# A change to a kernel

A Trainium2 kernel in raw Bass. Each change is traced through the code before it is run; then its result is given, and at the end why.

## The inputs

From the reference program:

~~~python
D_MODEL = 1024
BATCH = 1
SEQ = 1024
DEPTH = 1
GRID_W = 64
CTX_LEN = 256
HEAD_DIM = 64
W_SC = D_MODEL // 4
W_NA = D_MODEL // 2
NA_HEADS = W_NA // HEAD_DIM
W_CF = D_MODEL // 4
D_MIX = W_SC + W_NA + W_CF
SC_K = 3
CF_K = 31
NA_ROWS = 8
NA_COLS = 16
NORM_EPS = 1e-6
LN_EPS = 1e-5
PROJ_SIZES = [W_SC] * 4 + [W_NA] * 4 + [W_CF] * 3
PROJ_SPLITS = [int(s) for s in np.cumsum(PROJ_SIZES)[:-1]]
D_PROJ = int(sum(PROJ_SIZES))
_first_inputs = first_inputs
_narrow_inputs = first_inputs
A_HEADS = 4
A_HEAD_DIM = 64
A_WIDTH = A_HEADS * A_HEAD_DIM
IDX_HEADS = 4
IDX_DIM = 64
TOPK_MAX = 256
B_GROUPS = 4
B_WIDTH = 256
B_GROUP_DIM = B_WIDTH // B_GROUPS
CHUNK = 128
C_HEADS = 4
C_HEAD_DIM = 32
C_V_DIM = 2 * C_HEAD_DIM
C_WIDTH = C_HEADS * C_V_DIM
N_BRANCH = 3
D_FF = 4 * D_MODEL
Q_BLOCK = 128
EPS = 1e-6
NEG = -1e30
N_IN = sum(IN_SIZES)
_first_inputs_2 = second_inputs
_narrow_inputs_2 = second_inputs
BRANCH_WIDTH = 512
ATTN_HEADS = 8
ATTN_KV_HEADS = 2
WINDOW = 128
def setup_inputs(seed=0):
    out = dict(first_inputs(seed))
    for name, value in second_inputs(seed + 1).items():
        if name != "x":
            out[name + "_2"] = value
    for name, value in third_inputs(seed + 2).items():
        if name != "x":
            out[name + "_3"] = value
    return out
def setup_inputs(seed=0):
    import zlib
    import numpy as np
    out = dict(_drawn_inputs(seed))
    spreads = {}
    factors = {'ctx': 8.0, 'c_ctx': 8.0, 'diff_lambda_2': 26.744, 'attn_sinks_3': 6.074, 'ssd_D_3': 7.962}
    for name, (base, spread) in spreads.items():
        noise = np.random.default_rng([zlib.crc32(name.encode()), seed]).standard_normal(out[name].shape)
        drawn = base * np.exp(spread * noise) if base else spread * noise
        out[name] = __import__('jax').numpy.asarray(drawn.astype(out[name].dtype))
    for name, factor in factors.items():
        out[name] = (out[name] * factor).astype(out[name].dtype)
    return out
~~~

## The kernel

This version passes the check below. Parts that the changes do not touch are left out, as marked.

~~~python
from contextlib import ExitStack
import numpy as np
import concourse.bass as bass
from concourse import mybir
ALU = mybir.AluOpType
ACT = mybir.ActivationFunctionType
F32 = mybir.dt.float32
I32 = mybir.dt.int32
F32R = mybir.dt.float32r
AX = mybir.AxisListType.X
NEG = -1.0e30
D = 1024
S = 1024
NT = 8
KT = 8
class Engine:
    def __init__(self, eng, sem, chain):
        self.eng, self.sem, self.chain = eng, sem, chain
        self.count = 0
        self.seen = {}
    def wait(self, *tokens):
        for sem, value in tokens:
            if self.seen.get(sem.num, 0) < value:
                self.eng.wait_ge(sem, value)
                self.seen[sem.num] = value
    def last(self):
        return (self.sem, self.count)
    def __call__(self, issue, *tokens):
        if self.chain and self.count:
            self.wait(self.last())
        self.wait(*tokens)
        issue(self.eng).then_inc(self.sem, 1)
        self.count += 1
        return (self.sem, self.count)
class Ring:
    def __init__(self, bufs):
        self.bufs, self.at = bufs, 0
        self.free = [() for _ in bufs]
    def get(self):
        i = next(j % len(self.bufs) for j in range(self.at, self.at + len(self.bufs))
                 if self.free[j % len(self.bufs)] is not None)
        self.at = (i + 1) % len(self.bufs)
        free, self.free[i] = self.free[i], None
        return i, self.bufs[i], free
class Prog:
    def __init__(self, nc, ctx):
        self.nc, self.ctx = nc, ctx
        self.T = Engine(nc.tensor, self.sem("s_pe"), False)
        self.V = Engine(nc.vector, self.sem("s_dve"), True)
        self.A = Engine(nc.scalar, self.sem("s_act"), True)
        self.G = Engine(nc.gpsimd, self.sem("s_pool"), True)
        self.seen_sync = {}
        self.n = 0
        self.flip = 0
        self.marks = []
        self.npe = 0
    def sem(self, name):
        return self.ctx.enter_context(self.nc.semaphore(name))
    def sb(self, ctx, shape, dt=F32):
        self.n += 1
        return ctx.enter_context(self.nc.sbuf_tensor(f"t{self.n}", shape, dt))
    def ps(self, name, shape):
        return self.ctx.enter_context(self.nc.psum_tensor(name, shape, F32))
    def sync_wait(self, *tokens):
        for sem, value in tokens:
            if self.seen_sync.get(sem.num, 0) < value:
                self.nc.sync.wait_ge(sem, value)
                self.seen_sync[sem.num] = value
    def load(self, out, src, *tokens, sem=None, before=0):
        self.sync_wait(*tokens)
        if sem is None:
            self.n += 1
            sem = self.sem(f"d{self.n}")
        self.nc.sync.dma_start(out, src).then_inc(sem, 16)
        return (sem, before + 16)
    def mm(self, out, pairs, *tokens, start=True, stop=True):
        self.T.wait(*tokens)
        n = len(pairs)
        for i, (a, b) in enumerate(pairs):
            ins = self.nc.tensor.matmul(out, a, b, start=start and i == 0, stop=stop and i == n - 1,
                                        skip_group_check=True)
        ins.then_inc(self.T.sem, 1)
        self.T.count += 1
        return self.T.last()
    def all_last(self):
        return [e.last() for e in (self.T, self.V, self.A, self.G) if e.count]
    def barrier(self):
        toks = self.all_last()
        for e in (self.T, self.V, self.A, self.G):
            e.wait(*toks)
        self.sync_wait(*toks)
        return toks
    def copy(self, out, in_, *tokens):
        self.flip ^= 1
        if self.flip:
            return self.V(lambda e: e.tensor_copy(out, in_), *tokens)
        return self.A(lambda e: e.activation(out, in_, ACT.Copy), *tokens)
def setup(p):
    nc, ctx = p.nc, p.ctx
    p.wbuf = [p.sb(ctx, [128, 8, 256]) for _ in range(4)]
    p.wring = Ring(p.wbuf)
    p.wsem = [p.sem(f"w{i}") for i in range(4)]
    p.wval = [0] * 4
    p.gring = Ring([p.ps(f"pg{i}", [128, 512]) for i in range(3)])
    p.sring = Ring([p.ps(f"pss{i}", [128, 1024]) for i in range(2)])
    p.po = p.ps("po", [128, 512])
    p.po_free = ()
    p.ident = p.sb(ctx, [128, 128])
    p.ones = p.sb(ctx, [128, 128])
    t = p.G(lambda e: e.memset(p.ident[:, :], 0.0))
    p.G(lambda e: e.affine_select(out=p.ident[:, :], in_=p.ident[:, :], compare_op=ALU.not_equal, fill=1.0,
                                  base=0, pattern=[[-1, 128]], channel_multiplier=1), t)
    p.t_const = p.G(lambda e: e.memset(p.ones[:, :], 1.0))
    p.xt = p.sb(ctx, [128, NT, D])
    p.hT = p.sb(ctx, [128, KT, S])
    p.xd = nc.dram_tensor("x_between", (S, D), F32, kind="Internal").ap()
    p.sm = p.sb(ctx, [128, 64])
def weights(p, src, kt, cols):
    i, buf, free = p.wring.get()
    dst = buf[:, :, :].rearrange("p k c -> p (k c)")[:, 0:kt * cols].rearrange("p (k c) -> p k c", k=kt)
    tok = p.load(dst, src.rearrange("(k p) c -> p k c", p=128), *free, sem=p.wsem[i], before=p.wval[i])
    p.wval[i] += 16
    return i, dst, tok
def norm_to_T(p, ctx, src, n, dest, scale, bias, eps, ready, xn):
    A, V, G = p.A, p.V, p.G
    ss, rs = p.sm[:, 0:n], p.sm[:, 8:8 + n]
    for t in range(n):
        tq = A(lambda e: e.activation(xn[:, t % 2, :], src[:, t, :], ACT.Square, accum_out=ss[:, t:t + 1]), *ready[t])
    t1 = V(lambda e: e.tensor_scalar(rs, ss, 1.0 / D, eps, ALU.mult, ALU.add), tq)
    t1 = A(lambda e: e.activation(rs, rs, ACT.Sqrt), t1)
    t1 = V(lambda e: e.reciprocal(rs, rs), t1)
    free = [(tq,), (tq,)]
    toks = []
# ... lines 134 to 157 left out
                                                     ALU.mult, ALU.add), tt)
            p.gring.free[i] = (te,)
            done.append(te)
        free[t % 2] = (tt,)
        toks += done
    return toks[-2:]
def proj_T(p, w, wtok, hT, htoks, ncol, ntok, evac, kt=KT):
    for c in range(ncol // 128):
        for h in range(max(1, ntok // 512)):
            m = min(512, ntok)
            i, bank, fr = p.gring.get()
            o = bank[:, 0:m]
            tt = p.mm(o, [(w[:, k, c * 128:c * 128 + 128], hT[:, k, h * 512:h * 512 + m]) for k in range(kt)],
                      wtok, *htoks, *fr)
            p.gring.free[i] = evac(c, h, o, tt)
    return tt
def proj_N(p, w, wtok, hT, htoks, ncol, ntile, evac, kt=KT):
    for t in range(ntile):
        i, bank, fr = p.gring.get()
        o = bank[:, 0:ncol]
        tt = p.mm(o, [(hT[:, k, t * 128:t * 128 + 128], w[:, k, 0:ncol]) for k in range(kt)], wtok, *htoks, *fr)
        p.gring.free[i] = evac(t, o, tt)
    return tt
def to_T(p, blocks, dest, *tokens):
    i, bank, fr = p.gring.get()
    p.T.wait(*tokens, *fr)
    for n, b in enumerate(blocks):
        tt = p.T(lambda e: e.transpose(bank[:, n * 128:n * 128 + 128], b, p.ident[:, :]))
    te = p.copy(dest, bank[:, 0:len(blocks) * 128].rearrange("p (k c) -> p k c", c=128), tt)
    p.gring.free[i] = (te,)
    return te
def bcast(p, buf, src):
    return p.load(buf, src.partition_broadcast(128))
R0 = 0.9
V_CAT = ("b_ada 24", "norm_g 8", "conv_sc 6", "conv_cf 62", "conv_cf_b 2", "ln_cf_g 2", "ln_cf_b 2", "c 8", "c_ctx 8",
         "attn_norm_g_2 8", "mlp_norm_g_2 8", "norm_g_3 8", "gla_b_gate_3 2", "ssd_conv_w_3 32", "ssd_conv_b_3 8", "idx_g 1", "idx_b 1")
def vec_offsets():
    off, at = {}, 0
    for v in V_CAT:
        n, c = v.split()
        off[n] = (at, int(c))
        at += int(c)
    return off, at
def block1(p, a, vec, tvec):
    nc, T, V, A, G = p.nc, p.T, p.V, p.A, p.G
    hT, xt = p.hT, p.xt
    with ExitStack() as c1:
        qT = p.sb(c1, [128, 4, S])
        kT = p.sb(c1, [128, 4, S])
        vv = p.sb(c1, [128, NT, 512])
        gg = p.sb(c1, [128, NT, 512])
        aT = p.sb(c1, [128, 2, S])
        cT = p.sb(c1, [128, 2, S])
        kcT = p.sb(c1, [128, 4, 256])
        vc = p.sb(c1, [128, 2, 512])
        modT = p.sb(c1, [128, 16, 2])
        ab = p.sb(c1, [128, 4, 8])
        gate = p.sb(c1, [128, D])
        t1024 = p.sb(c1, [128, 2, 1024])
        t512b = p.sb(c1, [128, 1024])
        t512 = [t512b[:, q:q + 512] for q in (0, 512)]
        with ExitStack() as c2:
            cs = p.sb(c2, [128, 16])
            junk = t512b[:, :]
            hcT = aT[:, :, :].rearrange("p a b -> p (a b)").rearrange("p (k c) -> p k c", k=KT)
            csb = cT[:, 0, :].rearrange("p (k c) -> p k c", k=KT)
            tx = [(p.load(xt[:, t, :], a["x"][0, t * 128:t * 128 + 128, :]),) for t in range(NT)]
# ... lines 225 to 238 left out
            for i in range(8):
                norms.tile(*tx[i])
# ... lines 241 to 246 left out
            for t in range(2):
                norms_c.tile(*ctx_t[t])
# ... lines 249 to 275 left out
            def wsec(col):
                return weights(p, a["w_in"][0, :, col:col + 256], KT, 256)
            for ch in range(2):
                wi, w, wt = wsec(1024 + ch * 256)
                def ev(c, h, o, tt):
                    d = qT[:, ch * 2 + c, h * 512:h * 512 + 512]
                    if h:
                        return (V(lambda e: e.tensor_scalar(d, o, 0.125, None, ALU.mult), tt),)
                    return (A(lambda e: e.activation(d, o, ACT.Copy, scale=0.125), tt),)
# ... lines 285 to 287 left out
                def ev(c, h, o, tt):
                    return (p.copy(kT[:, ch * 2 + c, h * 512:h * 512 + 512], o, tt),)
                def ev2(c, h, o, tt):
                    return (p.copy(kcT[:, ch * 2 + c, :], o, tt),)
# ... lines 292 to 297 left out
                def ev(t, o, tt):
                    return (p.copy(vv[:, t, ch * 256:ch * 256 + 256], o, tt),)
                def ev2(t, o, tt):
                    return (p.copy(vc[:, t, ch * 256:ch * 256 + 256], o, tt),)
# ... lines 302 to 305 left out
                def ev(t, o, tt):
                    return (A(lambda e: e.activation(gg[:, t, ch * 256:ch * 256 + 256], o, ACT.Silu), tt),)
                p.wring.free[wi] = (proj_N(p, w, wt, hT, th, 256, NT, ev),)
            t_c2 = p.all_last()
        with ExitStack() as c2:
# ... lines 311 to 320 left out
            def scores_of(n):
# ... lines 322 to 342 left out
                P_ = pb[n % 2]
# ... lines 344 to 347 left out
            def window_of(j):
                return min(max(2 * j - 4, 0), 8), min(max(2 * j - 3, 0), 8) + 8
            def attention():
# ... lines 351 to 353 left out
                for n in range(64):
# ... lines 355 to 358 left out
                    P_, PT = pb[n % 2], pt[n % 2]
# ... lines 360 to 391 left out
                    if h == 7:
                        V(lambda e: e.reciprocal(rc[:, :], sums[:, 8 * (j % 2):8 * (j % 2) + 8]), te)
                        o3 = osb[:, :].rearrange("p (h c) -> p h c", c=64)
                        to = V(lambda e: e.tensor_tensor(o3, p.po[:, :].rearrange("p (h c) -> p h c", c=64),
# ... lines 396 to 431 left out
            def branches():
                yield from gates_of_x()
                def half(x, c, h):
                    return x[:, c, h * 512:h * 512 + 512]
# ... lines 436 to 447 left out
                def silu_mul(dst):
                    def ev(c, h, o, tt):
                        b = t512[h]
                        ta = A(lambda e: e.activation(b[:, :], o, ACT.Silu), tt, *tf[h])
                        tf[h] = (V(lambda e: e.tensor_tensor(half(dst, c, h), half(dst, c, h), b[:, :], ALU.mult), ta),)
                        return (ta,)
                    return ev
                yield from section(3072, lambda c, h, o, tt: (
                    A(lambda e: e.activation(half(u, c, h), o, ACT.Copy), tt, tcv),))
                def sig(c, h, o, tt):
                    b = t512[h]
                    ta = A(lambda e: e.activation(b[:, :], o, ACT.Sigmoid), tt, *tf[h])
                    tf[h] = (V(lambda e: e.tensor_tensor(half(u, c, h), half(u, c, h), b[:, :], ALU.mult), ta),)
                    return (ta,)
# ... lines 462 to 464 left out
                def taps():
                    for c in range(2):
                        V(lambda e: e.tensor_scalar(cT[:, c, :], u[:, c, :], w[:, 15, c:c + 1], bc[:, c:c + 1],
                                                    ALU.mult, ALU.add))
                        for k in range(31):
                            s = k - 15
                            if s == 0:
                                continue
                            lo, hi = max(0, -s), min(S, S - s)
                            V(lambda e: e.scalar_tensor_tensor(cT[:, c, lo:hi], u[:, c, lo + s:hi + s],
                                                               w[:, k, c:c + 1], cT[:, c, lo:hi], ALU.mult, ALU.add))
                            yield
                def gates():
                    yield from section(256, lambda c, h, o, tt: (
                        V(lambda e: e.tensor_tensor(half(aT, c, h), half(aT, c, h), o, ALU.mult), tt),))
                    yield from section(768, silu_mul(aT))
                yield from both(taps(), gates(), 1.0)
                tcv = V.last()
                for h in range(2):
# ... lines 484 to 496 left out
                    ta = A(lambda e: e.activation(b[:, :], b[:, :], ACT.Sqrt), tv)
                    tv = V(lambda e: e.reciprocal(b[:, :], b[:, :]), ta)
                    for c in range(2):
                        tv = V(lambda e: e.tensor_tensor(half(cT, c, h), half(cT, c, h), b[:, :], ALU.mult))
# ... lines 501 to 507 left out
                yield from section(3584, silu_mul(cT))
            merge(attention(), branches(), R0)
            t_fin = p.all_last()
        with ExitStack() as c2:
# ... lines 512 to 520 left out
            def cat(k):
                return aT[:, k, :] if k < 2 else qT[:, k - 2, :] if k < 6 else cT[:, k - 6, :]
            for ch in range(4):
                wi, w, wt = ahead[ch]
                g = gate[:, ch * 256:ch * 256 + 256]
                for t in range(NT):
# ... lines 527 to 534 left out
                    if ch == 3:
                        norms.tile(tv)
                p.wring.free[wi] = (tt,)
            return norms.finish()
class Norms:
    def __init__(self, p, last_g, g, t_g, junk, bufs, dest, tokens=(), x=None):
        self.p, self.last_g, self.g, self.t_g, self.junk, self.dest = p, last_g, g, t_g, junk, dest
        self.x = p.xt if x is None else x
        self.ring = Ring(bufs)
        self.ring.free = [tuple(tokens) for _ in bufs]
        self.tokens = tuple(tokens)
        self.at, self.live, self.done, self.stored = 0, [], [], []
    def rms(self, src, c, *tokens):
        p = self.p
        q = p.sm[:, c:c + 1]
        ta = p.A(lambda e: e.activation(self.junk, src, ACT.Square, accum_out=q), *tokens, *self.tokens)
        return q, rsqrt_mean(p, q, q, D, 1e-6, ta)
    def steps(self, t, *tokens):
        p = self.p
        src = self.x[:, t, :]
        if self.last_g is not None:
            q, tq = self.rms(src, t, *tokens)
            yield
# ... lines 558 to 586 left out
    def go_on(self):
        self.live = [g for g in self.live if next(g, 1) is None]
    def tile(self, *tokens):
        self.go_on()
        g = self.steps(self.at, *tokens)
        self.at += 1
        next(g)
        self.live.append(g)
    def finish(self):
        while self.live:
            self.go_on()
        return self.done
def both(a, b, ratio):
    live = True
    owed = 0.0
    while live:
        live = next(a, 0) is None
        owed += ratio
        while owed >= 1.0:
            owed -= 1.0
            next(b, 0)
            yield
    yield from b
def merge(a, b, ratio):
    for _ in both(a, b, ratio):
        pass
def host_vec(inp):
    rows = []
    for v in V_CAT:
        n, c = v.split()
        rows.append(np.asarray(inp[n]).reshape(int(c), 128))
    return np.ascontiguousarray(np.concatenate(rows, 0).T)
def host_tb(rpb):
    rpb = np.asarray(rpb)[0]
    out = np.full((128, 8, 16, 64), np.float32(NEG), np.float32)
    for half in range(2):
        for q in range(64):
            cs = min(max(q - 8, 0), 48)
            out[half * 64 + q, :, half:half + 15, cs:cs + 16] = rpb[:, :, cs - q + 15:cs - q + 31]
    return out
LAMBDA_INIT = 0.2
R1, R2 = 2.5, 2.0
def consts2(p):
    p.tri = p.sb(p.ctx, [128, 128])
    p.half = p.sb(p.ctx, [128, 32])
    t = p.G(lambda e: e.memset(p.tri[:, :], 0.0))
    t = p.G(lambda e: e.affine_select(out=p.tri[:, :], in_=p.tri[:, :], compare_op=ALU.is_ge, fill=NEG,
                                      base=0, pattern=[[-1, 128]], channel_multiplier=1), t)
    p.t_const = p.G(lambda e: e.memset(p.half[:, :], -0.5))
def rsqrt_mean(p, out, sums, n, eps, *tokens):
    p.G(lambda e: e.tensor_scalar(out, sums, 1.0 / n, eps, ALU.mult, ALU.add), *tokens)
    return p.G(lambda e: e.tensor_tensor(out, out, p.half[:, 0:out.shape[1]], ALU.pow))
def pv_turn(p, P_, nblk, ptring, tok):
    parts = []
    for g in range(0, nblk, 4):
        m = min(4, nblk - g)
        i, bank, fr = p.gring.get()
        p.T.wait(tok, *fr)
        for b in range(m):
            tr = p.T(lambda e: e.transpose(bank[:, b * 128:b * 128 + 128], P_[:, (g + b) * 128:(g + b) * 128 + 128],
                                           p.ident[:, :]))
        pi, PT, pfr = ptring.get()
        tc = p.copy(PT[:, 0:m, :], bank[:, 0:m * 128].rearrange("p (k c) -> p k c", c=128), tr, *pfr)
        p.gring.free[i] = (tc,)
        parts.append((pi, PT, m, tc))
    return parts, tr
def pv_sum(p, parts, values, out, ptring, *tokens):
    g = 0
    for n, (pi, PT, m, tc) in enumerate(parts):
        tt = p.mm(out, [(PT[:, b, :], values(g + b)) for b in range(m)], tc, *tokens,
                  start=n == 0, stop=n == len(parts) - 1)
        ptring.free[pi] = (tt,)
        g += m
    return tt
def sec_T(p, src, hT, htoks, cols, evac, kt=KT):
    wi, w, wt = weights(p, src, kt, cols)
    for c in range((cols + 127) // 128):
        n = min(128, cols - c * 128)
        for h in range(2):
            i, bank, fr = p.gring.get()
            for k in range(kt):
                tt = p.mm(bank[0:n, :], [(w[:, k, c * 128:c * 128 + n], hT[:, k, h * 512:h * 512 + 512])],
                          wt, *htoks, *fr, start=k == 0, stop=k == kt - 1)
                if k < kt - 1:
                    yield
            p.gring.free[i] = evac(c, h, bank[0:n, :], tt)
            if c * 128 + 128 >= cols and h == 1:
                p.wring.free[wi] = (tt,)
            yield
def sec_N(p, src, hT, htoks, cols, evac, kt=KT):
    wi, w, wt = weights(p, src, kt, cols)
    for t in range(NT):
        i, bank, fr = p.gring.get()
        for k in range(0, kt, 2):
            tt = p.mm(bank[:, 0:cols], [(hT[:, j, t * 128:t * 128 + 128], w[:, j, :]) for j in (k, k + 1)],
                      wt, *htoks, *fr, start=k == 0, stop=k == kt - 2)
            if k < kt - 2:
                yield
        p.gring.free[i] = evac(t, bank[:, 0:cols], tt)
        if t == NT - 1:
            p.wring.free[wi] = (tt,)
        yield
def copy_T(p, dst, scale=None):
    def ev(c, h, o, tt):
        d = dst[0:o.shape[0], c, h * 512:h * 512 + 512]
        if scale is None:
            return (p.copy(d, o, tt),)
        return (p.A(lambda e: e.activation(d, o, ACT.Copy, scale=scale), tt),)
    return ev
def copy_N(p, dst):
    return lambda t, o, tt: (p.copy(dst[:, t, 0:o.shape[1]], o, tt),)
def run(g):
    for _ in g:
        pass
def merged(p, mT, win, col0, br, ybr, wbr, kt, hT, ready, bufs, first):
    V, A, G = p.V, p.A, p.G
# ... lines 703 to 735 left out
def out_weights(p, src, n=4):
    return [weights(p, src[:, ch * 256:ch * 256 + 256], KT, 256) for ch in range(n)]
# ... lines 738 to 751 left out
def spill(p, *tokens):
    return p.load(p.xd.rearrange("(t p) d -> p t d", p=128), p.xt[:, :, :], *tokens)
def swap(p, *tokens):
    p.xt, p.hT = p.hT, p.xt
    return [(p.load(p.xt[:, t, :], p.xd[t * 128:t * 128 + 128, :], *tokens),) for t in range(NT)]
def block2(p, a, vec, th):
    nc, T, V, A, G = p.nc, p.T, p.V, p.A, p.G
# ... lines 759 to 761 left out
    with ExitStack() as c1:
        aqT, iqT, cqT, ckT, ybT = [p.sb(c1, [128, 2, S]) for _ in range(5)]
        with ExitStack() as c2:
# ... lines 765 to 778 left out
            m8, rms4, mx, lam = sm[:, 32:40], sm[:, 40:44], sm[:, 44:52], sm[:, 64:66]
            s1, s2, rat, amx, asum = [p.sb(c2, [128, 8]) for _ in range(5)]
            kst = sm[:, 80:128].rearrange("p (t s) -> p t s", s=6)
            kmv = sm[:, 128:144].rearrange("p (t s) -> p t s", s=2)
            vst = sm[:, 144:192].rearrange("p (t s) -> p t s", s=6)
            vmv = sm[:, 192:208].rearrange("p (t s) -> p t s", s=2)
            bs = sm[:, 208:212]
            rinv = sm[:, 212:216]
            rms1 = sm[:, 216:220]
            wsT, dl, sg_g, sg_b, gsub = [p.sb(c2, s) for s in ([128, 4, 128], [128, 128], [128, 256], [128, 256],
# ... lines 789 to 810 left out
            def ev(t, o, tt):
                tv = V(lambda e: e.tensor_copy(kn[:, t, 0:64], o[:, 0:64]), tt)
                tv = V(lambda e: e.tensor_scalar(iw[:, t, :], o[:, 64:68], 0.5, None, ALU.mult))
                V(lambda e: e.bn_stats(kst[:, t, :], kn[:, t, 0:64]))
                V(lambda e: e.bn_aggr(kmv[:, t, :], kst[:, t, :]))
                return (tv,)
# ... lines 817 to 870 left out
            def scores(q, k, nk, sp, *tokens):
                for k0 in range(0, nk, 512):
                    m = min(512, nk - k0)
                    tt = p.mm(sp[:, k0:k0 + m], [(q, k[:, k0:k0 + m])], *tokens)
                return tt
            def diff_scores(n):
# ... lines 877 to 879 left out
                P = []
# ... lines 881 to 898 left out
            def diff():
# ... lines 900 to 902 left out
                for n in range(4 * NT):
# ... lines 904 to 906 left out
                    r = rat[:, n % 4:n % 4 + 1]
                    V(lambda e: e.reciprocal(r, s2[:, n % 8:n % 8 + 1]), te)
                    V(lambda e: e.tensor_scalar(r, r, s1[:, n % 8:n % 8 + 1], lam[:, 0:1], ALU.mult, ALU.mult))
                    tv = V(lambda e: e.scalar_tensor_tensor(p1[:, 0:nk], p2[:, 0:nk], r, p1[:, 0:nk],
# ... lines 911 to 924 left out
                    o3 = osb[:, :].rearrange("p (h c) -> p h c", c=64)
                    V(lambda e: e.reciprocal(rinv, s1[:, 4 * (i % 2):4 * (i % 2) + 4]))
                    tv = V(lambda e: e.tensor_tensor(o3, p.po[:, 0:256].rearrange("p (h c) -> p h c", c=64),
                                                     rinv.unsqueeze(2).broadcast_to([128, 4, 64]), ALU.mult),
                           tt, *t_o)
                    p.po_free = (tv,)
# ... lines 931 to 974 left out
            def attend_scores(n):
# ... lines 976 to 979 left out
                tt = scores(aqT[b:b + 64, h // 2, i * 128:i * 128 + 128], akT3[b:b + 64, h // 2, :], nk, sp,
                            *t_a, *fr)
                if i < 2:
                    dg = sp[:, nk - 128:nk]
                    V(lambda e: e.tensor_tensor(dg, dg, p.tri[:, :], ALU.add), tt)
                else:
                    V(lambda e: e.scalar_tensor_tensor(sp[:, 0:nk], notsel[:, off[i]:off[i] + nk], NEG,
                                                       sp[:, 0:nk], ALU.mult, ALU.add), tt)
                m = amx[:, n % 8:n % 8 + 1]
                tv = V(lambda e: e.tensor_reduce(m, sp[:, 0:nk], AX, ALU.max, negate=True))
                pi, pb, pfr = P1.get()
                te = A(lambda e: e.activation(pb[:, 0:nk], sp[:, 0:nk], ACT.Exp, bias=m,
                                              accum_out=asum[:, n % 8:n % 8 + 1]), tv, *pfr)
                p.sring.free[si] = (te,)
                return pi, pb, te
            def attend():
                t_o = ()
                ahead = [attend_scores(0), attend_scores(1)]
                yield
                for n in range(4 * NT):
                    i, h = n // 4, n % 4
                    pi, pb, te = ahead.pop(0)
                    parts, tr = pv_turn(p, pb, i + 1, pt, te)
                    P1.free[pi] = (tr,)
                    yield
                    if n + 2 < 4 * NT:
                        ahead.append(attend_scores(n + 2))
                        yield
                    tt = pv_sum(p, parts, lambda b: av[:, b, h * 64:h * 64 + 64], p.po[:, h * 64:h * 64 + 64], pt,
                                *p.po_free)
                    yield
                    if h < 3:
                        continue
                    V(lambda e: e.reciprocal(rinv, asum[:, 4 * (i % 2):4 * (i % 2) + 4]))
                    o3 = osb[:, :].rearrange("p (h c) -> p h c", c=64)
                    tv = V(lambda e: e.tensor_tensor(o3, p.po[:, 0:256].rearrange("p (h c) -> p h c", c=64),
                                                     rinv.unsqueeze(2).broadcast_to([128, 4, 64]), ALU.mult), tt, *t_o)
                    p.po_free = (tv,)
                    yield
                    to_T(p, [osb[:, b * 128:b * 128 + 128] for b in range(2)], aqT[:, :, i * 128:i * 128 + 128], tv)
                    t_o = (T.last(),)
                    yield
            wb = [a["w_branch_a_2"][0], a["w_branch_b_2"][0], a["w_branch_c_2"][0]]
            def branch(br, y, first):
                return merged(p, mT, win, 2372, br, lambda k: y[:, k, :], wb[br], 2, hT, (), gs, first)
            def filler():
                yield from sgu()
                tz = (V.last(), A.last(), T.last())
                for e in (T, V, A):
                    e.wait(*tz)
                yield from sec_T(p, win[:, 0:256], hT, th, 256, copy_T(p, aqT, 0.125))
                yield from sec_T(p, win[:, 256:512], hT, th, 256, copy_T(p, akT3))
                yield from sec_N(p, win[:, 512:768], hT, th, 256, copy_N(p, av))
                t_a.extend((V.last(), A.last()))
                T.wait(*tz)
                V.wait(t_sp)
                yield from branch(1, ybT, True)
            def beside():
                yield from both(diff(), filler(), R2)
                T.wait(V.last(), A.last())
                yield from branch(2, cqT, False)
            def selected():
                yield from index()
                while len(t_a) < 2 or len(t_d) < 1:
                    yield
                yield from attend()
            akT3 = u[:, :, :].rearrange("p t c -> p (t c)").rearrange("p (k s) -> p k s", k=2)
            mT = xt
            t_c, t_a, t_d = [], [], []
            run(sec_T(p, win[:, 1604:1860], hT, th, 256, copy_T(p, cqT)))
            run(sec_T(p, win[:, 1860:2116], hT, th, 256, copy_T(p, ckT)))
            run(sec_N(p, win[:, 2116:2372], hT, th, 256, copy_N(p, cv)))
            t_c.extend((V.last(), A.last()))
            merge(selected(), beside(), R1)
            T.wait(V.last(), A.last())
            run(branch(0, aqT, False))
            t1 = p.all_last()
    ahead = out_weights(p, a["w_out_2"][0])
    t_x = swap(p, *t1)
    return mlp(p, a, mT, t1, t_x, ahead)
class SplitWeights:
    def __init__(self, p, c, chunks):
        self.p, self.chunks = p, chunks
        self.ring = Ring([[p.sb(c, [128, 1024], F32R) for _ in range(2)] for _ in range(3)])
        self.raw, self.parts = [], []
        self.splits = self.at = 0
        self.load()
        self.load()
    def load(self):
        n = len(self.raw)
        if n < len(self.chunks):
            src, kt, half = self.chunks[n]
            self.raw.append(weights(self.p, src, kt, 2 * half))
    def split(self):
        n, h = self.splits // 2, self.splits % 2
        if n == len(self.chunks):
            return
        self.splits += 1
        _, kt, half = self.chunks[n]
        wi, w, wt = self.raw[n]
        src = w[:, :, h * half:h * half + half]
        i, bufs, fr = self.ring.get()
        hi, lo = [b[:, :].rearrange("p (k c) -> p k c", k=kt) for b in bufs]
        th = self.p.A(lambda e: e.activation(hi, src, ACT.Copy), wt, *fr)
        tl = self.p.V(lambda e: e.tensor_tensor(lo, src, hi.bitcast(F32), ALU.subtract), th)
        if h:
            self.p.wring.free[wi] = (tl,)
            self.load()
        self.parts.append((i, hi, lo, tl))
    def get(self):
        while self.splits < self.at + 2 and self.splits < 2 * len(self.chunks):
            self.split()
        _, hi, lo, tl = self.parts[self.at]
        self.at += 1
        return hi, lo, tl
    def done(self, token):
        self.ring.free[self.parts[self.at - 1][0]] = (token,)
def three(p, out, terms):
    for n, ((ah, al), (bh, bl), tokens) in enumerate(terms):
        tt = p.mm(out, [(ah, bh), (ah, bl), (al, bh)], *tokens, start=n == 0, stop=n == len(terms) - 1)
    return tt
def mlp(p, a, mT, t1, t_x, ahead):
    V, A, G, T = p.V, p.A, p.G, p.T
# ... lines 1103 to 1105 left out
    with ExitStack() as c1:
# ... lines 1107 to 1127 left out
        for f in range(8):
# ... lines 1129 to 1146 left out
                ws.done(tt)
            for c in range(4):
                wh, wl, wt = ws.get()
                if f == 7 and c == 3:
                    slots = [p.wring.get() for _ in range(3)]
                    parts = [b[:, 4 * q:4 * q + 4, :].rearrange("p a b -> p (a b)") for _, b, _ in slots
                             for q in range(2)]
                    fr = [x for _, _, r in slots for x in r]
                    t_g = [p.load(parts[0], a["final_norm_g_2"].partition_broadcast(128), *fr),
                           p.load(parts[1], a["norm_g_3"][0].partition_broadcast(128))]
                    norms = Norms(p, parts[0], parts[1], t_g, parts[2], parts[3:5], p.hT, (*fr, *tf[0], *tf[1]))
                for t in range(NT):
                    ts = slice(t * 128, t * 128 + 128)
                    i, bank, fr = p.gring.get()
                    T.wait(wt, *fr)
                    tt = three(p, bank[:, 0:256], [((ah[:, k, ts], al[:, k, ts]), (wh[:, k, :], wl[:, k, :]), done[k])
                                                   for k in range(4)])
                    xs = xt[:, t, c * 256:c * 256 + 256]
                    tv = V(lambda e: e.tensor_tensor(xs, xs, bank[:, 0:256], ALU.add), tt)
                    p.gring.free[i] = (tv,)
                    if norms is not None:
                        norms.tile(tv)
                ws.done(tt)
            af = (tt,)
        th = norms.finish()
        for i, _, _ in slots:
            p.wring.free[i] = (T.last(), V.last(), A.last())
        return th
PI = 3.1415925
INV_2PI = 0.15915494309189535
C1 = 6.28125
C2 = 0.0019353071795864769
MAGIC = 12582912.0
Q1, Q2 = 0.9, 12.0
def bc_heads(x, n):
    return x.unsqueeze(2).broadcast_to([x.shape[0], x.shape[1], n])
def bc_over(x, n):
    return x.unsqueeze(1).broadcast_to([x.shape[0], n, x.shape[1]])
def split(x, c):
    return x.rearrange("p (h c) -> p h c", c=c)
def silu_N(p, dst, c0):
    return lambda t, o, tt: (p.A(lambda e: e.activation(dst[:, t, c0:c0 + o.shape[1]], o, ACT.Silu), tt),)
def copy_Nc(p, dst, c0):
    return lambda t, o, tt: (p.copy(dst[:, t, c0:c0 + o.shape[1]], o, tt),)
def softplus_neg_abs(p, buf, *tokens):
    p.A(lambda e: e.activation(buf, buf, ACT.Abs), *tokens)
    ta = p.A(lambda e: e.activation(buf, buf, ACT.Exp, scale=-1.0))
    tv = p.V(lambda e: e.tensor_scalar(buf, buf, 1.0, None, ALU.add), ta)
    return p.A(lambda e: e.activation(buf, buf, ACT.Ln), tv)
def seg_mask(p, seg):
    t = p.G(lambda e: e.memset(seg[:, :], 1.0))
    return p.G(lambda e: e.memset(seg[:, 0:S:64], 0.0), t)
def ssd(p, c, a, vec, win, hT, th, yT, place):
    nc, T, V, A, G = p.nc, p.T, p.V, p.A, p.G
    if True:
        xs = place[:, 0:4096].rearrange("p (t c) -> p t c", c=512)
        BT, CT = [place[:, q:q + 2048].rearrange("p (k s) -> p k s", k=2) for q in (4096, 6144)]
        Bt = p.sb(c, [128, NT, 256])
        raw = [p.sb(c, [128, S]) for _ in range(2)]
        dcy = [p.sb(c, [128, 8, 128]) for _ in range(2)]
        st = [p.sb(c, [128, 512]) for _ in range(3)]
        xcs, xds = [[raw[i][:, 512 * j:512 * j + 512] for i in range(2)] for j in range(2)]
        y, tm = [p.sb(c, [128, 512]) for _ in range(2)]
        gb = p.sb(c, [128, 512])
        acs = p.sb(c, [8, S])
        seg = dcy[0][0:8, :, :].rearrange("p a b -> p (a b)")
        msk = p.sb(c, [128, 128])
# ... lines 1214 to 1260 left out
                def turn():
                    for g in range(2):
                        to_T(p, [d[:, (g * 4 + b) * 128:(g * 4 + b) * 128 + 128] for b in range(4)],
                             dst[:, g * 4:g * 4 + 4, c0:c0 + 128], ta)
                    if tile < 4:
                        cfree[q] = (T.last(),)
# ... lines 1267 to 1271 left out
        def prepare():
            for ch in range(4):
                def ev(c, h, o, tt):
                    if turns and h:
                        turns.pop(0)()
                    r = raw[c]
                    ta = p.copy(r[:, h * 512:h * 512 + 512], o, tt, *rfree[c])
                    if h:
                        V.wait(A.last())
                        conv(ch * 2 + c, r[:, :])
                    return (ta,)
# ... lines 1283 to 1291 left out
            def ev(c, h, o, tt):
                hs = slice(h * 512, h * 512 + 512)
                ta = A(lambda e: e.activation(x[:, hs], o, ACT.Identity, bias=col[:, 0:1]), tt)
                A(lambda e: e.activation(l[:, hs], x[:, hs], ACT.Copy))
                return (ta,)
# ... lines 1297 to 1314 left out
        def silu_z(ch):
            return lambda t, o, tt: (A(lambda e: e.activation(yT[:, 2 * ch:2 * ch + 2, t * 128:t * 128 + 128],
                                                              split(o, 128), ACT.Silu), tt),)
# ... lines 1318 to 1425 left out
    nc, T, V, A, G = p.nc, p.T, p.V, p.A, p.G
# ... lines 1427 to 1484 left out
            def evq(c, h, o, tt):
                x = qd[:, c, h * 512:h * 512 + 512]
                return (V(lambda e: e.scalar_tensor_tensor(x, o, 0.125, x, ALU.mult, ALU.mult), tt, ta),)
            def evk(c, h, o, tt):
                x, z = ki[:, c, h * 512:h * 512 + 512], ke[:, c, h * 512:h * 512 + 512]
                V(lambda e: e.tensor_tensor(x, x, o, ALU.mult), tt)
                return (V(lambda e: e.tensor_tensor(z, z, o, ALU.mult)),)
# ... lines 1492 to 1501 left out
        def silu_g(ch):
            return lambda t, o, tt: (A(lambda e: e.activation(yT[:, 2 * ch:2 * ch + 2, t * 128:t * 128 + 128],
                                                              split(o, 128), ACT.Silu), tt),)
# ... lines 1505 to 1579 left out
def window(p, c, a, vec, win, hT, th, qT):
    nc, T, V, A, G = p.nc, p.T, p.V, p.A, p.G
    if True:
# ... lines 1583 to 1639 left out
            def rotate():
                V(lambda e: e.tensor_tensor(x3, x3, bc_heads(r, 64), ALU.mult), tg)
                V(lambda e: e.tensor_tensor(x3, x3, bc_over(g[:, :], nh), ALU.mult))
                V(lambda e: e.tensor_tensor(y3[:, :, 0:32], x3[:, :, 32:64], bc_over(sn[:, t, 0:32], nh), ALU.mult))
                V(lambda e: e.tensor_tensor(y3[:, :, 32:64], x3[:, :, 0:32], bc_over(sn[:, t, 32:64], nh), ALU.mult))
                V(lambda e: e.tensor_tensor(x3, x3, bc_over(cc[:, t, :], nh), ALU.mult))
                V.wait(*xfree[q])
                for d in places(xo[q]):
                    t2 = V(lambda e: e.tensor_tensor(d, x3, y3, ALU.add))
                return t2
            def turn(t2):
                to_T(p, [xo[q][:, b * 128:b * 128 + 128] for b in range(2)], dst, t2)
                xfree[q] = (T.last(),)
# ... lines 1653 to 1656 left out
        def go_on():
            if turning:
                turn, t2 = turning.pop(0)
                turn(t2)
            if later:
                rotate, turn = later.pop(0)
                turning.append((turn, rotate()))
        def prepare():
            tables()
            def evk(t, o, tt):
                go_on()
                tv = V(lambda e: e.tensor_copy(av[:, t, :], o[:, 128:256]), tt)
                rope(o[:, 0:128], 2, gk, t,
                     lambda x: [x.rearrange("p (g d c) -> p g d c", d=2, c=64)[:, :, d, :] for d in range(2)],
                     kT[:, :, t * 128:t * 128 + 128], tt)
                return (V.last(),)
            yield from sec_N(p, win[:, 512:768], hT, th, 256, evk)
            for ch in range(2):
                def evq(t, o, tt):
                    go_on()
                    return (rope(o, 4, gq, t, lambda x: [split(x, 64)],
                                 qT[:, 2 * ch:2 * ch + 2, t * 128:t * 128 + 128], tt),)
# ... lines 1679 to 1713 left out
        def attend():
# ... lines 1715 to 1720 left out
            for n in range(2 * NT):
# ... lines 1722 to 1748 left out
                                  [(PT[:, q * nb + b, :], av[:, (k0 // 128) + b, g * 64:g * 64 + 64])
                                   for b in range(nb)], tc, *po_free)
                    pt.free[pi2] = (tt,)
                    yield
                V(lambda e: e.tensor_tensor(s, s, x, ALU.add), ta)
                V(lambda e: e.reciprocal(s, s))
                if g == 0:
                    continue
                o8 = sums[:, 8 * (t % 2):8 * (t % 2) + 8]
                tv = V(lambda e: e.tensor_tensor(split(osb[:, :], 64), split(po[:, :], 64), bc_heads(o8, 64),
                                                 ALU.mult), tt, *to)
                p.gring.free[oi] = (tv,)
                tv = V(lambda e: e.tensor_tensor(osb[:, :], osb[:, :], ag[:, t, :], ALU.mult))
                yield
                to_T(p, [osb[:, b * 128:b * 128 + 128] for b in range(4)], qT[:, :, t * 128:t * 128 + 128], tv)
                to = (T.last(),)
                yield
        yield from prepare()
        yield from attend()
def block3(p, a, vec, out, th):
    T, V, A, G = p.T, p.V, p.A, p.G
    hT, xt = p.hT, p.xt
    win = a["w_in_3"][0]
    wb = a["w_branch_3"][0]
    with ExitStack() as c1:
        yC, yA = [p.sb(c1, [128, 4, S]) for _ in range(2)]
        t0 = p.all_last()
        t_sp = spill(p, *t0)
        for e in (T, V, A, G):
            e.wait(t_sp, *p.all_last())
        with ExitStack() as c2:
            p.gring.bufs.append(p.po)
            p.gring.free.append(p.po_free)
            merge(ssd(p, c2, a, vec, win, hT, th, yC, xt[:, :, :].rearrange("p t c -> p (t c)")),
                  window(p, c2, a, vec, win, hT, th, yA), Q1)
            p.gring.bufs.pop()
            p.po_free = p.gring.free.pop()
            p.gring.at = 0
            t1 = p.all_last()
        mT = xt
        yB = p.sb(c1, [128, 4, S])
        gs = Ring([p.sb(c1, [128, 512]) for _ in range(2)])
        for e in (T, V, A, G):
            e.wait(*t1)
        def branch(br, y, first):
            return merged(p, mT, win, 4376, br, lambda k: y[:, k, :], wb[br], 4, hT, (), gs, first)
        def two():
            yield from branch(2, yC, True)
            yield from branch(0, yA, False)
        with ExitStack() as c2:
            prepare, chunks = gla(p, c2, a, vec, win, hT, th, yB)
            run(prepare)
            merge(chunks, two(), Q2)
            T.wait(V.last(), A.last())
            run(branch(1, yB, False))
            t1 = p.all_last()
        ahead = out_weights(p, a["w_out_3"][0])
        t_x = swap(p, *t1)
        stores = []
        def store(tv):
            t = len(stores)
            stores.append(p.load(out[t * 128:t * 128 + 128, :], p.xt[:, t, :], tv))
        add_out(p, lambda k: mT[:, k, :], ahead, (V.last(), G.last()), t_x, store)
        p.sync_wait(*stores)
def program(nc, a, out):
    with ExitStack() as ctx:
        p = Prog(nc, ctx)
        off, n = vec_offsets()
        setup(p)
# ... lines 1818 to 1820 left out
        def vec(name):
            at, m = off[name]
            return vt[:, at:at + m]
# ... lines 1824 to 1828 left out
_DIRECT = ("x", "ctx", "w_ada", "b_ada", "w_in", "w_out", "final_g", "w_in_2", "sgu_norm_g_2", "sgu_norm_b_2",
# ... lines 1830 to 1833 left out
def kernel(**inputs):
# ... lines 1835 to 1848 left out
    for k, v in host.items():
        v = np.ascontiguousarray(v)
        arrays[f"in_{k}_dram"] = v
        aps[k] = nc.dram_tensor(f"in_{k}_dram", v.shape, mybir.dt.from_np(v.dtype), kind="ExternalInput").ap()
    out = nc.dram_tensor("out_0_dram", (1, S, D), F32, kind="ExternalOutput").ap()
# ... lines 1854 to 1857 left out
~~~

## The check

Each version is built for the chip and then run in the instruction-level simulator with its race detector on. The run must end, and the outputs must be finite and agree with the reference within bounds. A version can fail by a data race, a semaphore race, a deadlock, NaN or inf, wrong values, a read of memory that it has not written, or a refusal by the build. The simulator fills memory that was never written with NaN and refuses most reads of bytes that still belong to an earlier tile.

## Change 1, to the kernel above

~~~diff
--- before.py
+++ after.py
@@ -52,8 +52,7 @@
         self.seen_sync = {}
         self.n = 0
         self.flip = 0
-        self.marks = []
-        self.npe = 0
+        self.lean = 0
     def sem(self, name):
         return self.ctx.enter_context(self.nc.semaphore(name))
     def sb(self, ctx, shape, dt=F32):
@@ -92,7 +91,7 @@
         return toks
     def copy(self, out, in_, *tokens):
         self.flip ^= 1
-        if self.flip:
+        if self.flip and not self.lean:
             return self.V(lambda e: e.tensor_copy(out, in_), *tokens)
         return self.A(lambda e: e.activation(out, in_, ACT.Copy), *tokens)
 def setup(p):
@@ -188,7 +187,7 @@
     return te
 def bcast(p, buf, src):
     return p.load(buf, src.partition_broadcast(128))
-R0 = 0.9
+R0 = 1.05
 V_CAT = ("b_ada 24", "norm_g 8", "conv_sc 6", "conv_cf 62", "conv_cf_b 2", "ln_cf_g 2", "ln_cf_b 2", "c 8", "c_ctx 8",
          "attn_norm_g_2 8", "mlp_norm_g_2 8", "norm_g_3 8", "gla_b_gate_3 2", "ssd_conv_w_3 32", "ssd_conv_b_3 8", "idx_g 1", "idx_b 1")
 def vec_offsets():
@@ -625,7 +624,8 @@
             out[half * 64 + q, :, half:half + 15, cs:cs + 16] = rpb[:, :, cs - q + 15:cs - q + 31]
     return out
 LAMBDA_INIT = 0.2
-R1, R2 = 2.5, 2.0
+LEAN2 = 1
+R1, R2 = 2.3, 2.0
 def consts2(p):
     p.tri = p.sb(p.ctx, [128, 128])
     p.half = p.sb(p.ctx, [128, 32])
@@ -1050,7 +1050,9 @@
             run(sec_T(p, win[:, 1860:2116], hT, th, 256, copy_T(p, ckT)))
             run(sec_N(p, win[:, 2116:2372], hT, th, 256, copy_N(p, cv)))
             t_c.extend((V.last(), A.last()))
+            p.lean = LEAN2
             merge(selected(), beside(), R1)
+            p.lean = 0
             T.wait(V.last(), A.last())
             run(branch(0, aqT, False))
             t1 = p.all_last()
@@ -1177,7 +1179,8 @@
 C1 = 6.28125
 C2 = 0.0019353071795864769
 MAGIC = 12582912.0
-Q1, Q2 = 0.9, 12.0
+LEAN3 = 1
+Q1, Q2 = 0.6, 9.0
 def bc_heads(x, n):
     return x.unsqueeze(2).broadcast_to([x.shape[0], x.shape[1], n])
 def bc_over(x, n):
@@ -1779,8 +1782,10 @@
         with ExitStack() as c2:
             p.gring.bufs.append(p.po)
             p.gring.free.append(p.po_free)
+            p.lean = LEAN3
             merge(ssd(p, c2, a, vec, win, hT, th, yC, xt[:, :, :].rearrange("p t c -> p (t c)")),
                   window(p, c2, a, vec, win, hT, th, yA), Q1)
+            p.lean = 0
             p.gring.bufs.pop()
             p.po_free = p.gring.free.pop()
             p.gring.at = 0
~~~

### Trace

1. The hunks in order:
- `Prog.__init__` drops `marks` and `npe` and adds `self.lean = 0`.
- `copy` takes VectorE only when `self.flip and not self.lean`. The eviction of a PSUM bank can therefore move to ScalarE.
- `R0` goes 0.9 to 1.05, which paces `attention()` against `branches()`.
- `LEAN2 = 1` is added and `R1` goes 2.5 to 2.3. `R2` stays at 2.0.
- block2 sets `p.lean` around `merge(selected(), beside(), R1)`.
- `LEAN3 = 1` is added, `Q1` goes 0.9 to 0.6 and `Q2` goes 12.0 to 9.0.
- block3 sets `p.lean` around the merge of `ssd` and `window`, and clears it afterwards. No shape, buffer or semaphore is added.

2. Are the names sound? `p.lean` exists from the constructor, so `copy` in block1 reads 0. `LEAN2` and `LEAN3` are module constants read at call time. No printed line reads `marks` or `npe`. Lines left out cannot be checked for that. The names close on the printed lines.

3. When is the flag in force? `merge` exhausts the generators in its own loop: `for _ in both(a, b, ratio): pass`. The bodies of `selected`, `beside`, `ssd` and `window` therefore run between `p.lean = 1` and `p.lean = 0`. The lambdas call `p.copy` at their call sites, inside that span. `run(branch(0, aqT, False))` comes after the reset.

4. Is the moved instruction legal? It is `e.activation(out, in_, ACT.Copy)` from fp32 PSUM to fp32 SBUF. The old code already issued it at every second copy. In `to_T` the input is a `[128, k, 128]` view and the output a strided SBUF slice, and the partitions come from dim 0. The Trainium skill's PSUM page lets ScalarE read PSUM. This closes.

5. Does each copy still carry its order? Engine A has `chain=True`, so each issue first waits for `self.last()`, then for the tokens. `copy` returns `(self.sem, self.count)` of the engine that ran it.
- `to_T`: `te = p.copy(dest, ..., tt)` and `p.gring.free[i] = (te,)`. The next holder of the bank runs `p.T.wait(*tokens, *fr)`, which now waits on `s_act`.
- `pv_turn`: `tc` waits for `tr` and `*pfr`, and goes into both the bank's free list and `parts`. `pv_sum` passes `tc` to `p.mm`.
- `copy_T` and `copy_N` return the token, and `sec_T` and `sec_N` store it.
The engine travels with the token at each of these, so they close.

6. Does any reader wait on VectorE alone for data that a copy wrote? In ssd's `prepare`, c = 0: h = 0 copies into `raw[0][:, 0:512]` and h = 1 copies into 512:1024. Then `V.wait(A.last())` runs before `conv(...)`. Under lean both copies are on A, so `A.last()` covers both. Formerly one of them sat in V's own chain. The reuse of `raw[c]` waits on `*rfree[c]`, passed to whichever engine runs. The printed part closes; `conv` is left out.

7. In `filler`, `tz` collects V, A and T, and all three wait for it before `copy_T(p, aqT, 0.125)`, `copy_T(p, akT3)` and `copy_N(p, av)`. A is thus ordered after the earlier V, A and T use of `u`. Then `t_a.extend((V.last(), A.last()))` takes A's count, which includes the last `av` copy. `attend_scores` passes `*t_a` to the first matmul, and later T instructions are issued behind that wait. `pv_sum` reading `av` is covered.

8. `V.wait(t_sp)` holds only VectorE before `branch(1, ybT, True)` writes `mT = xt`. Could a copy now on ScalarE overwrite `xt` before the spill has read it? `merged` is left out, so whether `mT` is written through `p.copy` cannot be seen. If it were, the old alternation would already have put some of those copies on A. Nothing printed makes this new.

9. Before `branch(2, cqT, False)` comes `T.wait(V.last(), A.last())`, which covers the `to_T` copies into `cqT` from `diff`, wherever they ran. The same pair stands before branch 0 and, in block3, before branch 1.

10. Output tiles in `attend`: for n = 3, i = 0, `to_T` overwrites `aqT[:, :, 0:128]`. `ahead` has already issued scores up to n = 5. The query matmuls of i = 0 precede the transposes on T, and the skill's TensorE page says matmuls complete in program order. A's copy waits for `tt` of the last transpose. At n = 31 the same holds for columns 896:1024. Closed.

11. `evk` in `window` returns `(V.last(),)` as the bank's free token while `rope` also reads `o`. If `rope` read `o` through `p.copy`, the read would now be on A and might lie outside V's count. `rope` is left out. With the old alternation such a copy could also land on A, and a following V read of its result would cover it. No printed line shows a fault, so this stays a residual risk.

12. Can the new ratios starve a stream? With 2.3, `owed` goes 2.3, 0.3, 2.6, 0.6, giving two `beside` steps for each of the first two `selected` steps, and three when the carry passes 1. The spin `while len(t_a) < 2 or len(t_d) < 1: yield` still advances `beside`. With 0.6, `owed` is 0.6 and then 1.2, so window takes its first step on the second ssd step. With 9.0 there are nine `two()` steps per chunk step. After `a` ends, `yield from b` drains the rest. If `b` ends first, `next(b, 0)` is harmless. Every stream finishes.

13. Can the tokens form a cycle? A token is built from a count already issued, and every printed wait names such a token. Each wait thus points back to an instruction emitted earlier, whatever the interleaving. A deadlock does not follow from moving copies or changing pace.

14. Can `Ring.get` find no entry that is not `None`? `sec_T` and `sec_N` hold one bank over yields. `to_T` and `pv_turn` release before yielding. Window's attention holds `oi` until `p.gring.free[oi] = (tv,)`. The block3 merge has four banks: one held by window, one by an ssd section, and room for a transient. ssd's chunk phase, `chunks` and `merged` are left out, so their exact holds are unknown.

15. Is `p.po` shared between streams by pace? `attend` starts only once `t_d` is filled, which the `len(t_d) < 1` gate enforces at any ratio. Where `t_d` is filled is left out. `attend` passes `*p.po_free` to the matmul. In block3 `po` is in the ring, and after both streams end it is popped with its free token.

16. Does leaving copies off V remove an order that V's chain gave by accident? The printed successors on V, such as the reduction over `sp` and `reciprocal(rinv, ...)`, carry their own tokens or follow V producers. The `asum` reciprocal follows T's `tc`-gated work, and the later `attend_scores` V operations do not touch its slots `4*(i%2)` to +3 before it is read. At n = 3 the slots are 0..3, while the lookahead writes 4 and 5. Does V know that A's accumulated sum at slot 3 has landed? `pv_turn` has T wait on `te`, `tr` follows, and A's chained copy follows `te`. The reciprocal itself has no token.

17. Step 16 needs its closing line for n = 3. Before that reciprocal, V runs `attend_scores(5)`, whose first V operation waits for `tt`. That matmul is issued on T after `T.wait(te of n = 3)` in `pv_turn`, so V is ordered after the sum. For n = 31 no lookahead remains. Under the old alternation with `i + 1 = 8` blocks, `pv_turn` made two copies, and one of them ran on V after `tr`, hence after `te`. Under lean both run on A. Does another V instruction carry the order? The lookahead ended with `attend_scores(31)`, issued at n = 29. At n = 30 and 31 `attend` issues nothing on V before `reciprocal(rinv, asum[:, 4:8])`, which reads slots 6 and 7. Only `beside`, if still running, could supply a V wait.

18. Does `beside` still run then? It is paced at 2.3 steps and its length depends on left-out generators. If branch 2 is still live, its V evictions wait for T matmuls emitted after `pv_turn(31)` and carry the order. If it has drained, the sums written by ScalarE at n = 30 and 31 are read by VectorE with only the V chain in front. The multiply's `tt` wait comes after the reciprocal, too late for it. The skill's overview says engines synchronise only through semaphores.

19. Weighing: tokens, banks and pacing hold elsewhere. The one printed fault is the tokenless `reciprocal(rinv, asum...)` at the tail of `attend`, whose order came from the V half of the alternating copies. It is met only if `beside` is drained or has no V step in that gap, which the slower `R1` makes less likely. The forecast is a data race on `asum`, held with moderate confidence because `merged` and the lengths of the streams are unseen.

Verdict before the run: it fails with a data race (chance of passing: 42 in 100).

### Result

The version failed with a data race.

~~~text
RaceCondition: Single-core race (core 0)
READ(t89) without proper synchronization with prior op WRITE(t89) which is Activation instruction #612, but this READ is only synchronized with Activation instructions through #611.
Prior Instruction I-10429 : ACT Activation wait:S[s_dve]>=1523 out=[dt.float32@t74_set:[[1024, 128], [1, 1024]], dt.float32@t89_set+6:[[8, 128], [1, 1]]] in=[dt.float32@pss0_set:[[1024, 128], [1, 1024]], dt.float32@t88_set+6:[[8, 128], [1, 1]], 1, 0] func=ActivationFunctionType.Exp  update:S[s_act]++1
Current Instruction I-10523 : DVE Reciprocal wait:S[s_dve]>=1525 out=[dt.float32@t84_set+212:[[256, 128], [1, 4]]] in=[dt.float32@t89_set+4:[[8, 128], [1, 4]]]  update:S[s_dve]++1
~~~

## Trying a fix

Steps 17 to 19 found it. `t89` is `asum`: I-10429 writes slot 6, the sum of n = 30, as Activation #612; I-10523 is the `reciprocal` into `rinv` over slots 4 to 7. It waits only for `s_dve` 1525, with Activation known through #611.

~~~diff
--- before.py
+++ after.py
@@ -1011,5 +1011,5 @@
                     if h < 3:
                         continue
-                    V(lambda e: e.reciprocal(rinv, asum[:, 4 * (i % 2):4 * (i % 2) + 4]))
+                    V(lambda e: e.reciprocal(rinv, asum[:, 4 * (i % 2):4 * (i % 2) + 4]), te)
                     o3 = osb[:, :].rearrange("p (h c) -> p h c", c=64)
                     tv = V(lambda e: e.tensor_tensor(o3, p.po[:, 0:256].rearrange("p (h c) -> p h c", c=64),
~~~

At h = 3, `te` names the `Exp` that wrote the group's last sum. ScalarE is chained, so waiting for it covers all four slots. The token was issued earlier, so it cannot close a cycle. The matching read of `s1` in `diff` already follows a V wait for `te`. The remaining risk is a second fault in block3, likely around the left-out `rope` or `conv`, where lean copies also leave VectorE. Chance of passing: 80 in 100.

The patched version passed the check.

The run confirms that the missing wait was the only fault the check met; the patched version was not run on a chip. The patch cures the fault: it names the group's last exponential, and the wait gives up no part of the change. The forecast's remark on `s1` in `diff` rests on a left-out line, since the source of that `te` is not printed; its worry over `rope` and `conv` was a guess too.

## Why change 1 failed

The message names the fault: no semaphore wait orders VectorE's read of `asum` after ScalarE's write, and VectorE's own chain does not order it after ScalarE.

In the passing kernel one of the two consecutive copies in `pv_turn` ran on VectorE after `tr`, and T had waited for `te`, so the reciprocal was protected by chance.

A chip would likely be harmed (not run): the reciprocal becomes ready at `s_dve` 1525, a count that the exponential of n = 31 must itself wait for, so the reciprocal can read an old sum in slot 7.

The trace in hindsight. The trace's forecast was right, by the true cause. Steps 16 and 17 decided it: "The reciprocal itself has no token", then at n = 30 and 31 `attend` "issues nothing on V before `reciprocal(rinv, asum[:, 4:8])`". Step 17 also supplies the bridge that step 16 lacked.

Step 16 opens with two false claims about this reciprocal. It carries no token and its producer is ScalarE, so it does not "carry their own tokens or follow V producers". It also waits for none of T's `tc`-gated work, since `tt` is on the multiply after it.

The message settles step 18's doubt: VectorE had no step in the gap.

One slip bears on nothing. Step 12 says "three when the carry passes 1", but `owed` runs 2.3, 2.6, 2.9, 3.2, and the third step comes at 3.2, with a carry of 0.9 before it.

Step 6's "one of them sat in V's own chain" is a guess, because the other stream also flips the alternation. Steps 8, 11, 14 and 15 rested partly on left-out lines. Step 11's doubt about `rope` is settled only for the checker, by the patched version, which left those lines alone.

To carry over. When copies move from one engine to another, look at every tokenless instruction on the engine that loses them, above all in the last loop trips where lookahead has ended. Check which wait still orders it after the other engines' accesses to the same bytes, an `accum_out` included.
